# A change to a kernel

A Trainium2 kernel in Tile for eight cores. Each change is traced through the code before it is run; then its result is given, and at the end why.

## The inputs

From the reference program:

~~~python
D_MODEL = 2048
BATCH = 1
SEQ = 256
DEPTH = 1
GRID_W = 64
CTX_LEN = 256
N_HEADS_ATTN = 16
HEAD_DIM = 64
D_ATTN = N_HEADS_ATTN * HEAD_DIM
D_MIX = D_MODEL
D_CONV = D_MIX - D_ATTN
N_CONV_GROUPS = 16
CONV_WIDTH = 3
WIN_H = 8
WIN_W = 16
ROW_BLOCK = 2
D_FF = 5632
ROPE_BASE = 10000.0
EPS = 1e-6
N_MOD = 9
SPLITS = (D_ATTN, 2 * D_ATTN, 3 * D_ATTN, 3 * D_ATTN + D_CONV, 3 * D_ATTN + 2 * D_CONV)
D_IN = 3 * D_ATTN + 3 * D_CONV
kernel_name = "hybrid_na_shortconv_macaron_dit_layer"
_drawn_inputs = setup_float32
def setup_float32(seed: int = 0) -> dict:
    key = jax.random.key(0)
    ks = jax.random.split(key, 24)
    f32 = jnp.float32
    L, D = DEPTH, D_MODEL
    def nrm(k, shape, s):
        return jax.random.normal(k, shape, f32) * s
    def gain(k, shape):
        return 1.0 + 0.05 * jax.random.normal(k, shape, f32)
    return {
        "x": nrm(ks[0], (BATCH, SEQ, D), 1.0),
        "c": nrm(ks[1], (BATCH, D), 1.0),
        "ctx": nrm(ks[2], (BATCH, CTX_LEN, D), 1.0),
        "c_ctx": nrm(ks[3], (D,), 1.0),
        "w_ada": nrm(ks[4], (L, D, N_MOD * D), 0.5 * D ** -0.5),
        "b_ada": nrm(ks[5], (L, N_MOD * D), 0.02),
        "ff1_norm": gain(ks[6], (L, D)),
        "ff1_w_in": nrm(ks[7], (L, D, 2 * D_FF), D ** -0.5),
        "ff1_w_out": nrm(ks[8], (L, D_FF, D), D_FF ** -0.5),
        "mix_norm": gain(ks[9], (L, D)),
        "w_in": nrm(ks[10], (L, D, D_IN), D ** -0.5),
        "q_norm": gain(ks[11], (L, HEAD_DIM)),
        "k_norm": gain(ks[12], (L, HEAD_DIM)),
        "rpb": nrm(ks[13], (L, N_HEADS_ATTN, 2 * WIN_H - 1, 2 * WIN_W - 1), 0.1),
        "conv_w": nrm(ks[14], (L, CONV_WIDTH, D_CONV), CONV_WIDTH ** -0.5),
        "conv_b": nrm(ks[15], (L, D_CONV), 0.02),
        "out_norm_attn": gain(ks[16], (L, D_ATTN)),
        "out_norm_conv": gain(ks[17], (L, D_CONV)),
        "w_out": nrm(ks[18], (L, D_MIX, D), D_MIX ** -0.5),
        "ff2_norm": gain(ks[19], (L, D)),
        "ff2_w_in": nrm(ks[20], (L, D, 2 * D_FF), D ** -0.5),
        "ff2_w_out": nrm(ks[21], (L, D_FF, D), D_FF ** -0.5),
    }
def setup_float32(seed=0):
    import zlib
    import numpy as np
    out = dict(_drawn_inputs(seed))
    spreads = {}
    factors = {'ff1_norm': 7.116,
     'mix_norm': 2.911,
     'q_norm': 8.0,
     'k_norm': 8.0,
     'rpb': 40.716,
     'conv_b': 64.0,
     'out_norm_attn': 25.79,
     'out_norm_conv': 25.75,
     'ff2_norm': 8.0}
    for name, (base, spread) in spreads.items():
        noise = np.random.default_rng([zlib.crc32(name.encode()), seed]).standard_normal(out[name].shape)
        drawn = base * np.exp(spread * noise) if base else spread * noise
        out[name] = __import__('jax').numpy.asarray(drawn.astype(out[name].dtype))
    for name, factor in factors.items():
        out[name] = (out[name] * factor).astype(out[name].dtype)
    return out
def setup_inputs():
    return {k: jnp.asarray(v).astype(jnp.bfloat16) for k, v in setup_float32(0).items()}
~~~

## The kernel

This version passes the check below. Parts that the changes do not touch are left out, as marked.

~~~python
import numpy as np
import ml_dtypes
import concourse.bass as bass
import concourse.tile as tile
from concourse import mybir
BF = mybir.dt.bfloat16
F32 = mybir.dt.float32
F16 = mybir.dt.float16
HS = 2.0 ** -6
ALU = mybir.AluOpType
ACT = mybir.ActivationFunctionType
AX = mybir.AxisListType
GROUPS = [list(range(8))]
D = 2048
EPS = 1e-6
_ALL = ("core_a", "core_b", "hbm")
def input_shard_spec():
    return {
        "ff1_norm": (None, _ALL),
        "mix_norm": (None, _ALL),
        "ff2_norm": (None, _ALL),
        "rpb": (None, _ALL, None, None),
        "conv_w": (None, None, _ALL),
        "conv_b": (None, _ALL),
        "out_norm_attn": (None, _ALL),
        "out_norm_conv": (None, _ALL),
        "ff1_w_out": (None, _ALL, None),
    }
def _tables():
# ... lines 30 to 34 left out
    sn = np.concatenate([-np.sin(ar), np.sin(ar), -np.sin(ac), np.sin(ac)], 1)
    rope = np.stack([cs, sn], 0).astype(np.float32)
    rope = rope.reshape(2, 2, 128, 64).transpose(2, 0, 1, 3)
    qc = np.arange(64)
    st = np.clip(qc - 8, 0, 48)
# ... lines 40 to 42 left out
    mask = np.tile(m, (2, 4))[::-1]
    return np.ascontiguousarray(rope), np.ascontiguousarray(mask)
def kernel(tc, ins, outs):
    nc = tc.nc
    rope_np, mask_np = _tables()
    bf = ml_dtypes.bfloat16
    eye = np.eye(128, dtype=np.float32)
    consts = nc.inline_tensor(np.concatenate([eye, eye[::-1], mask_np], 1).astype(bf), name="cst_bf")
    eyef = nc.inline_tensor(eye, name="cst_eyef")
    ropet = nc.inline_tensor(rope_np.reshape(128, 256), name="cst_rope")
    SYNC = mybir.DependencyInfo(mybir.DependencyClass.Sync, mybir.DependencyReason.DATA)
    pid = nc.sync.partition_id()
    ET = mybir.EngineType
    with (
        tc.sbuf_pool(name="cst", bufs=1) as cp,
        tc.sbuf_pool(name="wts", bufs=1) as wp,
        tc.sbuf_pool(name="act", bufs=1) as ap,
        tc.psum_pool(name="ps", bufs=8) as pp,
        tc.manual_schedule(engines={ET.PE, ET.SP}),
    ):
        def T(shape, dt=F32, name=None, tag=None, pool=ap, **kw):
            return pool.tile(shape, dt, name=name, tag=tag or name, **kw)
        def PS(shape, dt=F32, name="bank"):
            return pp.tile(shape, dt, name=name, tag="bank")
        hist = []
        def bulk(out, in_, depth=3):
            i = nc.sync.dma_start(out=out, in_=in_)
            if len(hist) >= depth:
                tc.add_manual_dep(i.ins, hist[-depth].ins.name, SYNC, reason="throttle")
            hist.append(i)
            return i
        cs_raw = T([128, 2, 16], BF, "cs_raw")
        nc.scalar.dma_start(out=cs_raw[:, 0, :], in_=ins["c"][0].rearrange("(p k) -> p k", k=16))
        nc.scalar.dma_start(out=cs_raw[:, 1, :], in_=ins["c_ctx"].rearrange("(p k) -> p k", k=16))
        xt = [T([128, 2048], BF, f"xt{i}", tag=f"tok{i}") for i in range(2)]
        for i in range(2):
            nc.scalar.dma_start(out=xt[i][:], in_=ins["x"][0, i * 128:(i + 1) * 128, :])
        cbf = T([128, 512], BF, "cbf", pool=cp)
        nc.scalar.dma_start(out=cbf[:], in_=consts[:, :])
        ident = cbf[:, 0:128]
        anti = cbf[:, 128:256]
        eyf = T([128, 128], F32, "eyf", pool=cp)
        nc.scalar.dma_start(out=eyf[:], in_=eyef[:, :])
        mask = cbf[:, 256:512]
        par = T([32, 128], BF, "par", pool=cp)
        rows = [("ff1_norm", 0, 2), ("mix_norm", 2, 2), ("ff2_norm", 4, 2), ("out_norm_attn", 6, 1), ("out_norm_conv", 7, 1), ("conv_b", 11, 1)]
        for nm, r0, n in rows:
            nc.scalar.dma_start(out=par[r0:r0 + n, :], in_=ins[nm][0].rearrange("(r q) -> r q", q=128))
        nc.scalar.dma_start(out=par[8:11, :], in_=ins["conv_w"][0])
        bav = ins["b_ada"][0].rearrange("(j c q) -> j c q", c=16, q=128)
        wada = ins["w_ada"][0].rearrange("(p k) c -> p k c", k=16)
        ada_sb = {}
        ADA_SLOT = {1: "wq0", 0: "wq1", 2: "wm0", 4: "wm1", 3: "wm2", 5: "ada", 7: "wm0", 6: "wm1", 8: "wm2"}
        def load_ada(j):
            t = wp.tile([128, 16, 256], BF, name=f"ada{j}", tag=ADA_SLOT[j])
            for hf in range(2):
                bulk(t[:, hf * 8:(hf + 1) * 8, :], wada[:, hf * 8:(hf + 1) * 8, bass.ds(pid * 256 + j * 2048, 256)])
            ada_sb[j] = t
        load_ada(1)
        load_ada(0)
        for j in range(9):
            nc.sync.dma_start(out=par[12 + 2 * j:14 + 2 * j, :], in_=bav[j, bass.ds(pid * 2, 2), :])
        w1v = ins["ff1_w_in"][0].rearrange("(k p) (s c) -> p k s c", p=128, s=2)
        w2v = ins["ff2_w_in"][0].rearrange("(k p) (s c) -> p k s c", p=128, s=2)
        def load_ffin(v, nm):
            ts = []
            for k in range(16):
                t = wp.tile([128, 2, 704], BF, name=f"{nm}{k}", tag=f"ffin{k}")
                bulk(t[:], v[:, k, :, bass.ds(pid * 704, 704)])
                ts.append(t)
            return ts
        w1 = load_ffin(w1v, "w1_")
        xs = T([128, 2, 256], BF, "xs")
        csd = T([128, 2, 256], BF, "csd")
        nc.sync.dma_start(out=xs[:], in_=ins["x"][0].rearrange("(t p) c -> p t c", p=128)[:, :, bass.ds(pid * 256, 256)])
        nc.sync.dma_start(out=csd[:], in_=ins["ctx"][0].rearrange("(t p) c -> p t c", p=128)[:, :, bass.ds(pid * 256, 256)])
        ct = [T([128, 2048], BF, f"ct{i}", tag=f"tok{i}") for i in range(2)]
        for i in range(2):
            bulk(ct[i][:], ins["ctx"][0, i * 128:(i + 1) * 128, :])
        w1o = [wp.tile([128, 2, 2048], BF, name=f"w1o{i}", tag=f"wq{i}") for i in range(3)]
        for k in range(6):
            n = 128 if k < 5 else 64
            bulk(w1o[k // 2][:n, k % 2, :], ins["ff1_w_out"][0, k * 128:k * 128 + n, :])
        load_ada(2)
        load_ada(4)
        load_ada(3)
        wmix = [wp.tile([128, 16, 2, 128], BF, name=f"wmix{i}", tag=f"wm{i}") for i in range(3)]
        wmv = ins["w_in"][0].rearrange("(k p) (s c) -> p k s c", p=128, s=6)
        for i in range(3):
            for k in range(0, 16, 4):
                for s in range(2):
                    bulk(wmix[i][:, k:k + 4, s, :], wmv[:, k:k + 4, 2 * i + s, bass.ds(pid * 128, 128)])
        wo = wp.tile([128, 16, 256], BF, name="wo", tag="wo")
        wov = ins["w_out"][0].rearrange("(k p) c -> p k c", p=128)
        ones = T([128, 128], BF, "ones", pool=cp)
        nc.vector.memset(ones[:], 1.0)
        onesf = T([128, 128], F32, "onesf", pool=cp)
        nc.vector.memset(onesf[:], 1.0)
        ident16 = T([128, 128], F16, "ident16", pool=cp)
        nc.vector.tensor_copy(ident16[:], ident)
        csv = T([128, 16, 2], F16, "csv", pool=cp)
        for v in range(2):
            nc.scalar.activation(csv[:, :, v], cs_raw[:, v, :], ACT.Silu)
        I32 = mybir.dt.int32
        def rsqrt(dst, src, scale, bias, shape, nm):
            x = T(shape, F32, f"rqx{nm}")
            y = T(shape, F32, f"rqy{nm}")
            t = T(shape, F32, f"rqt{nm}")
            nc.vector.tensor_scalar(x[:], src, scale, bias, ALU.mult, ALU.add)
            nc.vector.tensor_scalar(t[:].bitcast(I32), x[:].bitcast(I32), 1, None, ALU.logical_shift_right)
            nc.vector.tensor_scalar(y[:].bitcast(I32), t[:].bitcast(I32), -1, 0x5F3759DF, ALU.mult, ALU.add)
            for it in range(3):
                nc.vector.tensor_tensor(t[:], y[:], y[:], ALU.mult)
                nc.vector.scalar_tensor_tensor(t[:], t[:], -0.5, x[:], ALU.mult, ALU.mult)
                nc.vector.scalar_tensor_tensor(dst if it == 2 else y[:], t[:], 1.5, y[:], ALU.add, ALU.mult)
        def norm_T(tiles, nm):
            xT = T([128, 16, 256], F16, f"{nm}nT", tag=f"{nm}nT")
            for i, t in enumerate(tiles):
                ss = T([128, 1], F32, f"{nm}ss{i}")
                junk = T([128, 2048], BF, f"junk{nm}{i}", tag="snd0")
                nc.scalar.activation(junk[:], t[:], ACT.Square, accum_out=ss[:])
                rs = T([128, 1], F32, f"{nm}rs{i}")
                rsqrt(rs[:], ss[:], 1.0 / D, EPS, [128, 1], f"{nm}{i}")
                t16 = t[:].bitcast(F16)
                nc.vector.tensor_scalar(t16, t[:], rs[:], None, ALU.mult)
                for g in range(2):
                    ps = PS([128, 8, 128], F16)
                    for k in range(8):
                        kk = g * 8 + k
                        nc.tensor.transpose(ps[:, k, :], t16[:, kk * 128:(kk + 1) * 128], ident16[:])
                    (nc.vector.tensor_copy if g else nc.scalar.copy)(xT[:, g * 8:(g + 1) * 8, i * 128:(i + 1) * 128], ps[:])
            return xT
        xnT = norm_T(xt, "x")
        pps = PS([128, 32], BF)
        nc.tensor.transpose(pps[:, :30], par[:30, :], ident[:30, :30])
        pt = T([128, 32], F32, "pt", pool=cp)
        nc.vector.tensor_copy(pt[:, :30], pps[:, :30])
        pb1 = T([128, 18], F32, "pb1", pool=cp)
        nc.vector.tensor_scalar(pb1[:], pt[:, 12:30], 1.0, None, ALU.add)
        def ada_mm(j):
            ps = PS([128, 2, 2], F32)
            for h in range(2):
                for k in range(16):
                    nc.tensor.matmul(ps[:, h, :], lhsT=ada_sb[j][:, k, h * 128:(h + 1) * 128], rhs=csv[:, k, :], start=(k == 0), stop=(k == 15))
            return ps
        def bias2(j, b=None):
            src = pt[:, 12 + 2 * j:14 + 2 * j] if b is None else b[:, 2 * j:2 * j + 2]
            return src.unsqueeze(2).to_broadcast([128, 2, 2])
        def ada_scale(j, grow, dst, mul=1.0):
            ps = ada_mm(j)
            t = T([128, 2, 2], F32, f"adat{j}")
            nc.vector.tensor_tensor(t[:], ps[:], bias2(j, pb1), ALU.add)
            g = pt[:, grow:grow + 2].unsqueeze(2).to_broadcast([128, 2, 2])
            if mul != 1.0:
                nc.vector.scalar_tensor_tensor(dst, t[:], float(mul), g, ALU.mult, ALU.mult)
            else:
                nc.vector.tensor_tensor(dst, t[:], g, ALU.mult)
        def ada_shift(j, dst):
            ps = ada_mm(j)
            nc.vector.tensor_tensor(dst, ps[:], bias2(j), ALU.add)
        def ada_gate(j, dst, mul):
            ps = ada_mm(j)
            nc.vector.tensor_tensor(dst, ps[:], bias2(j), ALU.add)
            if mul != 1.0:
                nc.vector.tensor_scalar(dst, dst, mul, None, ALU.mult)
        def ag(out, in_, pat, stream=None, extra=()):
            pairs = [(out, in_, pat)] + list(extra)
            with tc.collective(replica_groups=GROUPS, shared_outs=[o for o, _, _ in pairs], sems=1, stream=stream) as cc:
                (recv,) = cc.sems
                n = 0
                for o, i, p in pairs:
                    n += cc.remote_dma_broadcast_einops(o, i, remote_sem=recv, repeat=p, sizes={"a": 4, "p": 16} if "(a p)" in p else None)
                cc.wait_inc(recv, n, acquire=[o for o, _, _ in pairs])
        def a2a(out, in_, stream=None):
            with tc.collective(replica_groups=GROUPS, shared_outs=[out], sems=1, stream=stream) as cc:
                (recv,) = cc.sems
                n = cc.remote_dma_broadcast_einops(out, in_, remote_sem=recv, rearrange="R p S f -> S p R f")
                cc.wait_inc(recv, n, acquire=[out])
        m1s = T([128, 2, 4], F32, "m1s")
        m1 = T([128, 8, 2, 4], F32, "m1")
        ada_scale(1, 0, m1s[:, :, 0:2])
        ada_shift(0, m1s[:, :, 2:4])
        ag(m1[:].rearrange("p r h c -> p r (h c)"), m1s[:].rearrange("p h c -> p (h c)"), "R p f -> S p R f")
        def modulate_k(dst, src, mods, k, v):
            nc.vector.tensor_scalar(dst, src, mods[:, k // 2, k % 2, v:v + 1], mods[:, k // 2, k % 2, 2 + v:3 + v], ALU.mult, ALU.add)
        def lhs_in(w, k, f):
            c = f * 128 if f < 5 else (768 + (f - 5) * 128 if f < 10 else 640)
            return w[k][:].rearrange("p s c -> p (s c)")[:, c:c + 128]
        hx = xnT
        hidx = T([128, 6, 256], F16, "hidx")
        hidc = T([128, 6, 256], F16, "hidc")
        def silu_to(src, n, nm, p=128):
            t = T([128, n], F32, nm, tag={"s5x": "s50", "s5c": "s51"}.get(nm, nm))
            nc.scalar.activation(t[:p], src, ACT.Silu)
            return t
        def swiglu(dst, s, lo, hi):
            nc.vector.scalar_tensor_tensor(dst[0:64], lo, HS, s[0:64], ALU.mult, ALU.mult)
            if hi is not None:
                nc.vector.scalar_tensor_tensor(dst[64:128], hi, HS, s[64:128], ALU.mult, ALU.mult)
        banks = [PS([128, 512], F32) for _ in range(6)]
        for k in range(16):
            modulate_k(hx[:, k, :], xnT[:, k, :], m1, k, 0)
            for i in range(5):
                nc.tensor.matmul(banks[i][:, 0:256], lhsT=lhs_in(w1, k, i), rhs=hx[:, k, :], start=(k == 0), stop=(k == 15), skip_group_check=True)
                nc.tensor.matmul(banks[i][:, 256:512], lhsT=lhs_in(w1, k, 5 + i), rhs=hx[:, k, :], start=False, stop=(k == 15), skip_group_check=True)
            nc.tensor.matmul(banks[5][:, 0:256], lhsT=lhs_in(w1, k, 10), rhs=hx[:, k, :], start=(k == 0), stop=(k == 15), skip_group_check=True)
        prev = banks[5][64:128, 0:256]
        s5 = silu_to(banks[5][0:64, 0:256], 256, "s5x", 64)
        for i in range(5):
            s = silu_to(banks[i][:, 0:256], 256, f"sil{i % 2}")
            swiglu(hidx[:, i, :], s, prev, banks[i][0:64, 256:512])
            prev = banks[i][64:128, 256:512]
        swiglu(hidx[:, 5, :], s5, prev, None)
        cnT = norm_T(ct, "c")
        hc = cnT
        for k in range(16):
            modulate_k(hc[:, k, :], cnT[:, k, :], m1, k, 1)
        class FFIn:
            def __init__(self, w, h, n, nm):
                self.w, self.h, self.n, self.nm = w, h, n, nm
                ps = PS([128, n], F32)
                for k in range(16):
                    nc.tensor.matmul(ps[:], lhsT=lhs_in(w, k, 10), rhs=h(k), start=(k == 0), stop=(k == 15))
                self.prev = ps[64:128, :]
                self.s5 = silu_to(ps[0:64, :], n, f"s5{nm}", 64)
            def pair(self, i, dst, dst5):
                n = self.n
                ps = PS([128, 2, n], F32)
                for s in range(2):
                    for k in range(16):
                        nc.tensor.matmul(ps[:, s, :], lhsT=lhs_in(self.w, k, 5 * s + i), rhs=self.h(k), start=(k == 0), stop=(k == 15))
                s = silu_to(ps[:, 0, :], n, f"sil{i % 2}")
                swiglu(dst, s, self.prev, ps[0:64, 1, :])
                self.prev = ps[64:128, 1, :]
                if i == 4:
                    swiglu(dst5, self.s5, self.prev, None)
        ffc = FFIn(w1, lambda k: hc[:, k, :], 256, "c")
        ffc.pair(0, hidc[:, 0, :], None)
        class FF2In:
            def __init__(self, w, h, n, nm):
                self.w, self.h, self.n, self.nm = w, h, n, nm
                ps = PS([128, n + 1], F32)
                for k in range(16):
                    nc.tensor.matmul(ps[:], lhsT=lhs_in(w, k, 10), rhs=h[:, k, 0:n + 1], start=(k == 0), stop=(k == 15))
                self.ps0 = ps
            def begin(self, rb):
                n, self.rb, ps = self.n, rb, self.ps0
                bi = T([128, 1], F32, f"ffb5{self.nm}")
                nc.scalar.copy(bi[:], ps[:, n:n + 1])
                t = T([128, n], F32, f"fft5{self.nm}", tag="cgs")
                nc.vector.tensor_tensor(t[:], ps[:, 0:n], rb, ALU.mult)
                self.prev = (t[64:128], bi[64:128])
                self.s5 = T([128, n], F32, f"s5{self.nm}", tag=f"s5{self.nm[-1]}")
                nc.scalar.activation(self.s5[0:64], t[0:64], ACT.Silu, bias=bi[0:64], scale=1.0)
            def pair(self, i):
                n = self.n
                ps = PS([128, 2, n + 1], F32)
                for s in range(2):
                    for k in range(16):
                        nc.tensor.matmul(ps[:, s, :], lhsT=lhs_in(self.w, k, 5 * s + i), rhs=self.h[:, k, 0:n + 1], start=(k == 0), stop=(k == 15))
                return ps
            def finish(self, i, ps, dst, dst5):
                n = self.n
                bi = T([128, 2], F32, f"ffb{i % 3}")
# ... lines 307 to 309 left out
                s = T([128, n], F32, f"sil{i % 3}h", tag=f"sil{i % 2}")
                nc.scalar.activation(s[:], t[:, 0, :], ACT.Silu, bias=bi[:, 0:1], scale=1.0)
                nc.vector.scalar_tensor_tensor(dst[0:64], self.prev[0], self.prev[1], s[0:64], ALU.add, ALU.mult)
                nc.vector.scalar_tensor_tensor(dst[64:128], t[0:64, 1, :], bi[0:64, 1:2], s[64:128], ALU.add, ALU.mult)
                self.prev = (t[64:128, 1, :], bi[64:128, 1:2])
                if i == 4:
                    nc.vector.scalar_tensor_tensor(dst5[0:64], self.prev[0], self.prev[1], self.s5[0:64], ALU.add, ALU.mult)
        def shard_T(src, nm):
            o = T([128, 2, 256], F32, nm)
            ps = PS([128, 2, 256], BF)
            for h in range(2):
                for t in range(2):
                    nc.tensor.transpose(ps[:, h, t * 128:(t + 1) * 128], src[:, t, h * 128:(h + 1) * 128], ident)
            nc.vector.tensor_copy(o[:], ps[:])
            return o
        xTs = shard_T(xs, "xTs")
        cTs = shard_T(csd, "cTs")
        def ff1_out(hid, nm, filler=None):
            recvs = []
            for half in range(2):
                snd = T([128, 8, 256], F16, f"snd{nm}{half}", tag=f"snd{half}")
                rcv = T([128, 8, 256], F16, f"rcv{nm}{half}", tag=f"rcv{half}")
                for S in range(8):
                    d = S * 2 + half
                    ps = PS([128, 256], F32)
                    for k in range(6):
                        n = 128 if k < 5 else 64
                        nc.tensor.matmul(ps[:], lhsT=w1o[k // 2][:n, k % 2, d * 128:(d + 1) * 128], rhs=hid[:n, k, :], start=(k == 0), stop=(k == 5))
                    (nc.vector.tensor_copy if S % 2 else nc.scalar.copy)(snd[:, S, :], ps[:])
                a2a(rcv[:], snd[:])
                recvs.append(rcv)
            return recvs
        def resid(dst, rcv, base, gate):
            nc.vector.tensor_tensor(rcv[:, 0:4, :], rcv[:, 0:4, :], rcv[:, 4:8, :], ALU.add)
            nc.vector.tensor_tensor(rcv[:, 0:2, :], rcv[:, 0:2, :], rcv[:, 2:4, :], ALU.add)
            nc.vector.tensor_tensor(rcv[:, 0, :], rcv[:, 0, :], rcv[:, 1, :], ALU.add)
            nc.vector.scalar_tensor_tensor(dst, rcv[:, 0, :], gate, base, ALU.mult, ALU.add)
        def stats_col(dst, srcs, n):
            m = n // 128
            ps = PS([128, m], F32)
            for t in range(m):
                for i, q in enumerate(srcs):
                    nc.tensor.matmul(ps[:, t:t + 1], lhsT=q[:, t * 128:(t + 1) * 128], rhs=ones[:, 0:1], start=(i == 0), stop=(i == len(srcs) - 1))
            nc.vector.tensor_copy(dst, ps[:])
        def rstd_cols(r8, m, nm):
            r = T([128, m], F32, f"rc{nm}")
            nc.vector.tensor_reduce(r[:], r8.rearrange("p r m -> p m r"), AX.X, ALU.add)
            rsqrt(r[:], r[:], HS * HS / D, HS * HS * EPS, [128, m], f"c{nm}")
            return r
        def bcast_cols(dst, r, m, nm):
            ps = PS([128, m, 128], F32)
            for j in range(m):
                dg = T([128, 128], F32, f"dg{j}")
                nc.vector.tensor_scalar(dg[:], eyf[:], r[:, j:j + 1], None, ALU.mult)
                nc.tensor.matmul(ps[:, j, :], lhsT=onesf[:], rhs=dg[:], start=True, stop=True)
            nc.scalar.copy(dst, ps[:])
        FT = {"x": "xnT", "c": "cnT", "f0": "tok0", "f1": "tok1"}
        def share_res(x1, gm, sh, n, nm):
            m = n // 128
            xb = T([128, 2, n + 2], F16, f"xb{nm}")
            sq = T([128, 2, n], BF, f"sq{nm}", tag="sq")
            for h in range(2):
# ... lines 372 to 375 left out
            stats_col(col[:], [sq[:, 0, :], sq[:, 1, :]], n)
            full = T([128, 8, 2, n + 2], F16, f"full{nm}", tag=FT[nm])
            r8 = T([128, 8, m], F32, f"r8{nm}")
            ag(full[:].rearrange("p r h f -> p r (h f)"), xb[:].rearrange("p h f -> p (h f)"), "R p f -> S p R f",
               extra=[(r8[:], col[:], "R p f -> S p R f")])
            return full[:].rearrange("p r h f -> p (r h) f"), rstd_cols(r8[:], m, nm)
        rx = ff1_out(hidx, "x")
        SQD = float(np.sqrt(D))
# ... lines 384 to 393 left out
        for hf in range(2):
            bulk(wo[:, hf * 8:(hf + 1) * 8, :], wov[:, hf * 8:(hf + 1) * 8, bass.ds(pid * 256, 256)])
        for i in range(1, 3):
            ffc.pair(i, hidc[:, i, :], hidc[:, 5, :])
# ... lines 398 to 400 left out
        rc = ff1_out(hidc, "c")
        w2 = load_ffin(w2v, "w2_")
        w2o = [wp.tile([128, 2, 8, 256], BF, name=f"w2o{i}", tag=f"wq{i}") for i in range(3)]
        w2l = wp.tile([128, 4, 256], BF, name="w2l", tag="w2l")
        w2ov = ins["ff2_w_out"][0].rearrange("(r f) c -> f r c", r=8)
        for k in range(5):
            bulk(w2o[k // 2][:, k % 2], w2ov[k * 128:(k + 1) * 128, :, bass.ds(pid * 256, 256)])
        for r in range(8):
            bulk(w2l[r * 16:(r + 1) * 16], ins["ff2_w_out"][0, r * 704 + 640:(r + 1) * 704, :].rearrange("(a p) c -> p a c", p=16)[:, :, bass.ds(pid * 256, 256)])
        rope = T([128, 2, 2, 64], F32, "rope", pool=cp)
        nc.gpsimd.dma_start(out=rope[:].rearrange("p a b c -> p (a b c)"), in_=ropet[:, :])
        qkg = T([128, 2, 64], BF, "qkg", pool=cp)
        nc.gpsimd.dma_start(out=qkg[:, 0, :], in_=ins["q_norm"][0].partition_broadcast(128))
        nc.gpsimd.dma_start(out=qkg[:, 1, :], in_=ins["k_norm"][0].partition_broadcast(128))
        ctab = T([128, 2, 4, 64], F32, "ctab", pool=cp)
        stab = T([128, 2, 4, 64], F32, "stab", pool=cp)
        kg8 = T([128, 2, 64], F32, "kg8", pool=cp)
        for g in range(4):
            qk = g // 2
            mul = 1.0 if qk == 0 else 8.0
            for tt in range(2):
                nc.vector.scalar_tensor_tensor(ctab[:, tt, g, :], rope[:, 0, tt, :], mul, qkg[:, qk, :], ALU.mult, ALU.mult)
                so = stab[:, tt, g, :].rearrange("p (b j i) -> p b j i", b=2, j=2)
                si = rope[:, 1, tt, :].rearrange("p (b j i) -> p b j i", b=2, j=2)
                gi = qkg[:, qk, :].rearrange("p (b j i) -> p b j i", b=2, j=2)
                for j in range(2):
                    nc.vector.scalar_tensor_tensor(so[:, :, j, :], si[:, :, j, :], mul, gi[:, :, 1 - j, :], ALU.mult, ALU.mult)
        for g in range(2):
            nc.vector.tensor_scalar(kg8[:, g, :], qkg[:, 1, :], 8.0, None, ALU.mult)
        bias = T([128, 2, 2, 256], BF, "bias", pool=cp)
        rp = ins["rpb"]
        for qt in range(2):
            for h in range(2):
                for a in range(2):
                    off = h * 465 + (7 - (2 * qt + 1 - a)) * 31 + 15 - 63
                    src = bass.AP(rp[:].tensor if hasattr(rp, "__getitem__") else rp, off, [[1, 64], [31, 4], [1, 64]])
                    nc.gpsimd.dma_start(out=bias[a * 64:(a + 1) * 64, qt, h, :].rearrange("p (r c) -> p r c", r=4), in_=src)
                nc.vector.tensor_tensor(bias[:, qt, h, :], bias[:, qt, h, :], mask, ALU.add)
        qT = T([128, 256], F16, "qT")
        kT = T([128, 512], F16, "kT")
        vv = T([128, 4, 128], BF, "vv")
        SCD = 64 * EPS
        def head_rstd(src, ng, nm):
            sq = T([128, ng * 64], F32, f"hsq{nm}", tag=f"ta{nm[-1]}")
            nc.scalar.activation(sq[:], src, ACT.Square)
            ss = T([128, ng], F32, f"hss{nm}")
            nc.vector.tensor_reduce(ss[:], sq[:].rearrange("p (g d) -> p g d", d=64), AX.X, ALU.add)
            rsqrt(ss[:], ss[:], 1.0, SCD, [128, ng], f"h{nm}")
            return ss
        bcol = T([128, 5], F32, "bcol")
        psb = PS([128, 5], F32)
        for j, (h, s) in enumerate([(hmx, 0), (hmx, 1), (hmx, 2)]):
            for k in range(16):
                nc.tensor.matmul(psb[:, j:j + 1], lhsT=wmix[s // 2][:, k, s % 2, :], rhs=h[:, k, 256:257], start=(k == 0), stop=(k == 15))
# ... lines 455 to 457 left out
        qkn = []
        for tt in range(2):
            ps = PS([128, 384], F32)
            for k in range(16):
                lh = hmx[:, k, tt * 128:(tt + 1) * 128]
                nc.tensor.matmul(ps[:, 0:256], lhsT=lh, rhs=wmix[0][:, k, :, :], start=(k == 0), stop=(k == 15), skip_group_check=True)
                nc.tensor.matmul(ps[:, 256:384], lhsT=lh, rhs=wmix[1][:, k, 0, :], start=False, stop=(k == 15), skip_group_check=True)
            qkv = T([128, 384], F32, f"qkv{tt}")
            nc.vector.scalar_tensor_tensor(qkv[:], ps[:], rcx[:, tt:tt + 1], brow[:].rearrange("p a b -> p (a b)"), ALU.mult, ALU.add)
            nc.scalar.copy(vv[:, tt, :], qkv[:, 256:384])
            rs = head_rstd(qkv[:, 0:256], 4, f"x{tt}")
            t1 = T([128, 256], F32, f"t1_{tt}", tag=f"tb{tt}")
            t2 = T([128, 256], F32, f"t2_{tt}", tag=f"tc{tt}")
            nc.vector.tensor_tensor(t1[:], qkv[:, 0:256], ctab[:, tt].rearrange("p g d -> p (g d)"), ALU.mult)
            pv = qkv[:, 0:256].rearrange("p (g j i) -> p g j i", j=2, i=16)
            t2v = t2[:].rearrange("p (g j i) -> p g j i", j=2, i=16)
            sv = stab[:, tt].rearrange("p g (b j i) -> p (g b) j i", j=2, i=16)
            for j in range(2):
                nc.vector.tensor_tensor(t2v[:, :, j, :], pv[:, :, 1 - j, :], sv[:, :, j, :], ALU.mult)
            nc.vector.tensor_tensor(t1[:], t1[:], t2[:], ALU.add)
            o = T([128, 256], F16, f"qkn{tt}")
            nc.vector.tensor_tensor(o[:].rearrange("p (g d) -> p g d", d=64), t1[:].rearrange("p (g d) -> p g d", d=64), rs[:].unsqueeze(2).to_broadcast([128, 4, 64]), ALU.mult)
            qkn.append(o)
# ... lines 481 to 490 left out
        for s in range(3):
# ... lines 492 to 494 left out
            ct3.append(t)
        for tt in range(2):
            ps = PS([128, 2, 128], F16)
            for g in range(2):
                nc.tensor.transpose(ps[:, g, :], qkn[tt][:, g * 128:(g + 1) * 128], ident16[:])
            nc.scalar.copy(qT[:, tt * 128:(tt + 1) * 128], ps[:, 0, :])
            nc.scalar.copy(kT[:, tt * 128:(tt + 1) * 128], ps[:, 1, :])
        zp = T([128, 258], F32, "zp", tag="xs")
        nc.vector.memset(zp[:], 0.0)
        nc.scalar.activation(ct3[1][:], ct3[1][:], ACT.Identity, bias=cb[:, 1:2], scale=1.0)
        nc.vector.scalar_tensor_tensor(zp[:, 1:257], ct3[2][:], cb[:, 2:3], ct3[1][:], ALU.add, ALU.mult)
        yc = T([128, 256], F32, "yc")
        nc.vector.tensor_scalar(yc[:], zp[:, 0:256], pt[:, 8:9], pt[:, 11:12], ALU.mult, ALU.add)
        nc.vector.scalar_tensor_tensor(yc[:], zp[:, 1:257], pt[:, 9:10], yc[:], ALU.mult, ALU.add)
        nc.vector.scalar_tensor_tensor(yc[:], zp[:, 2:258], pt[:, 10:11], yc[:], ALU.mult, ALU.add)
        nc.vector.scalar_tensor_tensor(yc[:], ct3[0][:], cb[:, 0:1], yc[:], ALU.add, ALU.mult)
        csq = T([128, 256], BF, "csq")
        nc.scalar.activation(csq[:], yc[:], ACT.Square)
        ccol = T([128, 2], F32, "ccol")
        cvs = T([128, 256], BF, "cvs")
        nc.vector.tensor_scalar(cvs[:], yc[:], pt[:, 7:8], None, ALU.mult)
        cvf = T([128, 8, 256], BF, "cvf", tag="snd0")
        c8 = T([128, 8, 2], F32, "c8")
# ... lines 518 to 530 left out
        kcn = []
        for tt in range(2):
            ps = PS([128, 256], F32)
            for k in range(16):
# ... lines 535 to 550 left out
        for tt in range(2):
# ... lines 552 to 558 left out
        prt = {}
        def score(qt, h):
            ps = PS([128, 512], F32)
            nc.tensor.matmul(ps[:, 0:256], lhsT=anti, rhs=bias[:, qt, h, :], start=True, stop=False)
# ... lines 563 to 574 left out
            return pr
        def attn_out(qt, prs):
            pts = []
            for h in range(2):
# ... lines 579 to 614 left out
        SQC = float(np.sqrt(1024.0))
# ... lines 616 to 685 left out
~~~

## The check

Each version is built for the chip and then run in the instruction-level simulator with its race detector on. The run must end, and the outputs must be finite and agree with the reference within bounds. A version can fail by a data race, a semaphore race, a deadlock, NaN or inf, wrong values, a read of memory that it has not written, or a refusal by the build. The simulator fills memory that was never written with NaN and refuses most reads of bytes that still belong to an earlier tile. Tile gives a tile its slot at its first write; tiles of one tag take their slots in the order in which the code first writes them, while other ready work may be reordered; a deadlock over slots is found when the kernel is built.

## Change 1, to the kernel above

~~~diff
--- before.py
+++ after.py
@@ -58,7 +58,7 @@
         tc.sbuf_pool(name="wts", bufs=1) as wp,
         tc.sbuf_pool(name="act", bufs=1) as ap,
         tc.psum_pool(name="ps", bufs=8) as pp,
-        tc.manual_schedule(engines={ET.PE, ET.SP}),
+        tc.manual_schedule(engines={ET.PE, ET.SP, ET.Pool}),
     ):
         def T(shape, dt=F32, name=None, tag=None, pool=ap, **kw):
             return pool.tile(shape, dt, name=name, tag=tag or name, **kw)
@@ -78,17 +78,12 @@
         for i in range(2):
             nc.scalar.dma_start(out=xt[i][:], in_=ins["x"][0, i * 128:(i + 1) * 128, :])
         cbf = T([128, 512], BF, "cbf", pool=cp)
-        nc.scalar.dma_start(out=cbf[:], in_=consts[:, :])
+        nc.gpsimd.dma_start(out=cbf[:], in_=consts[:, :])
         ident = cbf[:, 0:128]
         anti = cbf[:, 128:256]
-        eyf = T([128, 128], F32, "eyf", pool=cp)
-        nc.scalar.dma_start(out=eyf[:], in_=eyef[:, :])
         mask = cbf[:, 256:512]
         par = T([32, 128], BF, "par", pool=cp)
         rows = [("ff1_norm", 0, 2), ("mix_norm", 2, 2), ("ff2_norm", 4, 2), ("out_norm_attn", 6, 1), ("out_norm_conv", 7, 1), ("conv_b", 11, 1)]
-        for nm, r0, n in rows:
-            nc.scalar.dma_start(out=par[r0:r0 + n, :], in_=ins[nm][0].rearrange("(r q) -> r q", q=128))
-        nc.scalar.dma_start(out=par[8:11, :], in_=ins["conv_w"][0])
         bav = ins["b_ada"][0].rearrange("(j c q) -> j c q", c=16, q=128)
         wada = ins["w_ada"][0].rearrange("(p k) c -> p k c", k=16)
         ada_sb = {}
@@ -99,26 +94,35 @@
                 bulk(t[:, hf * 8:(hf + 1) * 8, :], wada[:, hf * 8:(hf + 1) * 8, bass.ds(pid * 256 + j * 2048, 256)])
             ada_sb[j] = t
         load_ada(1)
+        for cc in range(2):
+            nc.sync.dma_start(out=par[12 + 9 * cc:21 + 9 * cc, :], in_=bav[:, bass.ds(pid * 2 + cc, 1), :].rearrange("j c q -> j (c q)"))
         load_ada(0)
-        for j in range(9):
-            nc.sync.dma_start(out=par[12 + 2 * j:14 + 2 * j, :], in_=bav[j, bass.ds(pid * 2, 2), :])
+        for nm, r0, n in rows:
+            nc.gpsimd.dma_start(out=par[r0:r0 + n, :], in_=ins[nm][0].rearrange("(r q) -> r q", q=128))
+        nc.gpsimd.dma_start(out=par[8:11, :], in_=ins["conv_w"][0])
+        eyf = T([128, 128], F32, "eyf", pool=cp)
+        nc.gpsimd.dma_start(out=eyf[:], in_=eyef[:, :])
         w1v = ins["ff1_w_in"][0].rearrange("(k p) (s c) -> p k s c", p=128, s=2)
         w2v = ins["ff2_w_in"][0].rearrange("(k p) (s c) -> p k s c", p=128, s=2)
-        def load_ffin(v, nm):
+        def load_ffin(v, nm, hook=None):
             ts = []
             for k in range(16):
+                if hook:
+                    hook(k)
                 t = wp.tile([128, 2, 704], BF, name=f"{nm}{k}", tag=f"ffin{k}")
                 bulk(t[:], v[:, k, :, bass.ds(pid * 704, 704)])
                 ts.append(t)
             return ts
-        w1 = load_ffin(w1v, "w1_")
+        ct = [T([128, 2048], BF, f"ct{i}", tag=f"rcv{i}") for i in range(2)]
+        def ctx_hook(k):
+            if k in (6, 9):
+                i = (k - 6) // 3
+                bulk(ct[i][:], ins["ctx"][0, i * 128:(i + 1) * 128, :])
+        w1 = load_ffin(w1v, "w1_", ctx_hook)
         xs = T([128, 2, 256], BF, "xs")
         csd = T([128, 2, 256], BF, "csd")
         nc.sync.dma_start(out=xs[:], in_=ins["x"][0].rearrange("(t p) c -> p t c", p=128)[:, :, bass.ds(pid * 256, 256)])
         nc.sync.dma_start(out=csd[:], in_=ins["ctx"][0].rearrange("(t p) c -> p t c", p=128)[:, :, bass.ds(pid * 256, 256)])
-        ct = [T([128, 2048], BF, f"ct{i}", tag=f"tok{i}") for i in range(2)]
-        for i in range(2):
-            bulk(ct[i][:], ins["ctx"][0, i * 128:(i + 1) * 128, :])
         w1o = [wp.tile([128, 2, 2048], BF, name=f"w1o{i}", tag=f"wq{i}") for i in range(3)]
         for k in range(6):
             n = 128 if k < 5 else 64
@@ -145,19 +149,24 @@
             nc.scalar.activation(csv[:, :, v], cs_raw[:, v, :], ACT.Silu)
         I32 = mybir.dt.int32
         def rsqrt(dst, src, scale, bias, shape, nm):
+            m = shape[1]
             x = T(shape, F32, f"rqx{nm}")
             y = T(shape, F32, f"rqy{nm}")
             t = T(shape, F32, f"rqt{nm}")
-            nc.vector.tensor_scalar(x[:], src, scale, bias, ALU.mult, ALU.add)
+            nc.vector.tensor_scalar(x[:], src, 256.0 * scale, 256.0 * bias, ALU.mult, ALU.add)
             nc.vector.tensor_scalar(t[:].bitcast(I32), x[:].bitcast(I32), 1, None, ALU.logical_shift_right)
             nc.vector.tensor_scalar(y[:].bitcast(I32), t[:].bitcast(I32), -1, 0x5F3759DF, ALU.mult, ALU.add)
-            for it in range(3):
-                nc.vector.tensor_tensor(t[:], y[:], y[:], ALU.mult)
-                nc.vector.scalar_tensor_tensor(t[:], t[:], -0.5, x[:], ALU.mult, ALU.mult)
-                nc.vector.scalar_tensor_tensor(dst if it == 2 else y[:], t[:], 1.5, y[:], ALU.add, ALU.mult)
-        def norm_T(tiles, nm):
-            xT = T([128, 16, 256], F16, f"{nm}nT", tag=f"{nm}nT")
-            for i, t in enumerate(tiles):
+            for off in (-3.0, -12.0):
+                o = dst if off == -12.0 else y[:]
+                if m <= 2:
+                    for c in range(m):
+                        nc.vector.scalar_tensor_tensor(t[:, c:c + 1], y[:, c:c + 1], y[:, c:c + 1], x[:, c:c + 1], ALU.mult, ALU.mult)
+                else:
+                    nc.vector.tensor_tensor(t[:], y[:], y[:], ALU.mult)
+                    nc.vector.tensor_tensor(t[:], t[:], x[:], ALU.mult)
+                nc.vector.scalar_tensor_tensor(o, t[:], off, y[:], ALU.add, ALU.mult)
+        def norm_T(xT, i, t, nm):
+            if True:
                 ss = T([128, 1], F32, f"{nm}ss{i}")
                 junk = T([128, 2048], BF, f"junk{nm}{i}", tag="snd0")
                 nc.scalar.activation(junk[:], t[:], ACT.Square, accum_out=ss[:])
@@ -171,8 +180,10 @@
                         kk = g * 8 + k
                         nc.tensor.transpose(ps[:, k, :], t16[:, kk * 128:(kk + 1) * 128], ident16[:])
                     (nc.vector.tensor_copy if g else nc.scalar.copy)(xT[:, g * 8:(g + 1) * 8, i * 128:(i + 1) * 128], ps[:])
-            return xT
-        xnT = norm_T(xt, "x")
+        xnT = T([128, 16, 256], F16, "xnT")
+        cnT = T([128, 16, 256], F16, "cnT")
+        for i in range(2):
+            norm_T(xnT, i, xt[i], "x")
         pps = PS([128, 32], BF)
         nc.tensor.transpose(pps[:, :30], par[:30, :], ident[:30, :30])
         pt = T([128, 32], F32, "pt", pool=cp)
@@ -186,7 +197,7 @@
                     nc.tensor.matmul(ps[:, h, :], lhsT=ada_sb[j][:, k, h * 128:(h + 1) * 128], rhs=csv[:, k, :], start=(k == 0), stop=(k == 15))
             return ps
         def bias2(j, b=None):
-            src = pt[:, 12 + 2 * j:14 + 2 * j] if b is None else b[:, 2 * j:2 * j + 2]
+            src = (pt[:, 12:30] if b is None else b[:]).rearrange("p (c j) -> p j c", c=2)[:, j]
             return src.unsqueeze(2).to_broadcast([128, 2, 2])
         def ada_scale(j, grow, dst, mul=1.0):
             ps = ada_mm(j)
@@ -223,6 +234,35 @@
         ada_scale(1, 0, m1s[:, :, 0:2])
         ada_shift(0, m1s[:, :, 2:4])
         ag(m1[:].rearrange("p r h c -> p r (h c)"), m1s[:].rearrange("p h c -> p (h c)"), "R p f -> S p R f")
+        rope = T([128, 2, 2, 64], F32, "rope", pool=cp)
+        nc.gpsimd.dma_start(out=rope[:].rearrange("p a b c -> p (a b c)"), in_=ropet[:, :])
+        qkg = T([128, 2, 64], BF, "qkg", pool=cp)
+        nc.gpsimd.dma_start(out=qkg[:, 0, :], in_=ins["q_norm"][0].partition_broadcast(128))
+        nc.gpsimd.dma_start(out=qkg[:, 1, :], in_=ins["k_norm"][0].partition_broadcast(128))
+        ctab = T([128, 2, 4, 64], F32, "ctab", pool=cp)
+        stab = T([128, 2, 4, 64], F32, "stab", pool=cp)
+        kg8 = T([128, 2, 64], F32, "kg8", pool=cp)
+        for g in range(4):
+            qk = g // 2
+            mul = 1.0 if qk == 0 else 8.0
+            for tt in range(2):
+                nc.vector.scalar_tensor_tensor(ctab[:, tt, g, :], rope[:, 0, tt, :], mul, qkg[:, qk, :], ALU.mult, ALU.mult)
+                so = stab[:, tt, g, :].rearrange("p (b j i) -> p b j i", b=2, j=2)
+                si = rope[:, 1, tt, :].rearrange("p (b j i) -> p b j i", b=2, j=2)
+                gi = qkg[:, qk, :].rearrange("p (b j i) -> p b j i", b=2, j=2)
+                for j in range(2):
+                    nc.vector.scalar_tensor_tensor(so[:, :, j, :], si[:, :, j, :], mul, gi[:, :, 1 - j, :], ALU.mult, ALU.mult)
+        for g in range(2):
+            nc.vector.tensor_scalar(kg8[:, g, :], qkg[:, 1, :], 8.0, None, ALU.mult)
+        bias = T([128, 2, 2, 256], BF, "bias", pool=cp)
+        rp = ins["rpb"]
+        for qt in range(2):
+            for h in range(2):
+                for a in range(2):
+                    off = h * 465 + (7 - (2 * qt + 1 - a)) * 31 + 15 - 63
+                    src = bass.AP(rp[:].tensor if hasattr(rp, "__getitem__") else rp, off, [[1, 64], [31, 4], [1, 64]])
+                    nc.gpsimd.dma_start(out=bias[a * 64:(a + 1) * 64, qt, h, :].rearrange("p (r c) -> p r c", r=4), in_=src)
+                nc.vector.tensor_tensor(bias[:, qt, h, :], bias[:, qt, h, :], mask, ALU.add)
         def modulate_k(dst, src, mods, k, v):
             nc.vector.tensor_scalar(dst, src, mods[:, k // 2, k % 2, v:v + 1], mods[:, k // 2, k % 2, 2 + v:3 + v], ALU.mult, ALU.add)
         def lhs_in(w, k, f):
@@ -241,11 +281,16 @@
                 nc.vector.scalar_tensor_tensor(dst[64:128], hi, HS, s[64:128], ALU.mult, ALU.mult)
         banks = [PS([128, 512], F32) for _ in range(6)]
         for k in range(16):
+            if k in (9, 12):
+                i = (k - 9) // 3
+                norm_T(cnT, i, ct[i], "c")
             modulate_k(hx[:, k, :], xnT[:, k, :], m1, k, 0)
             for i in range(5):
                 nc.tensor.matmul(banks[i][:, 0:256], lhsT=lhs_in(w1, k, i), rhs=hx[:, k, :], start=(k == 0), stop=(k == 15), skip_group_check=True)
                 nc.tensor.matmul(banks[i][:, 256:512], lhsT=lhs_in(w1, k, 5 + i), rhs=hx[:, k, :], start=False, stop=(k == 15), skip_group_check=True)
             nc.tensor.matmul(banks[5][:, 0:256], lhsT=lhs_in(w1, k, 10), rhs=hx[:, k, :], start=(k == 0), stop=(k == 15), skip_group_check=True)
+        for k in range(16):
+            modulate_k(cnT[:, k, :], cnT[:, k, :], m1, k, 1)
         prev = banks[5][64:128, 0:256]
         s5 = silu_to(banks[5][0:64, 0:256], 256, "s5x", 64)
         for i in range(5):
@@ -253,10 +298,7 @@
             swiglu(hidx[:, i, :], s, prev, banks[i][0:64, 256:512])
             prev = banks[i][64:128, 256:512]
         swiglu(hidx[:, 5, :], s5, prev, None)
-        cnT = norm_T(ct, "c")
         hc = cnT
-        for k in range(16):
-            modulate_k(hc[:, k, :], cnT[:, k, :], m1, k, 1)
         class FFIn:
             def __init__(self, w, h, n, nm):
                 self.w, self.h, self.n, self.nm = w, h, n, nm
@@ -407,35 +449,6 @@
             bulk(w2o[k // 2][:, k % 2], w2ov[k * 128:(k + 1) * 128, :, bass.ds(pid * 256, 256)])
         for r in range(8):
             bulk(w2l[r * 16:(r + 1) * 16], ins["ff2_w_out"][0, r * 704 + 640:(r + 1) * 704, :].rearrange("(a p) c -> p a c", p=16)[:, :, bass.ds(pid * 256, 256)])
-        rope = T([128, 2, 2, 64], F32, "rope", pool=cp)
-        nc.gpsimd.dma_start(out=rope[:].rearrange("p a b c -> p (a b c)"), in_=ropet[:, :])
-        qkg = T([128, 2, 64], BF, "qkg", pool=cp)
-        nc.gpsimd.dma_start(out=qkg[:, 0, :], in_=ins["q_norm"][0].partition_broadcast(128))
-        nc.gpsimd.dma_start(out=qkg[:, 1, :], in_=ins["k_norm"][0].partition_broadcast(128))
-        ctab = T([128, 2, 4, 64], F32, "ctab", pool=cp)
-        stab = T([128, 2, 4, 64], F32, "stab", pool=cp)
-        kg8 = T([128, 2, 64], F32, "kg8", pool=cp)
-        for g in range(4):
-            qk = g // 2
-            mul = 1.0 if qk == 0 else 8.0
-            for tt in range(2):
-                nc.vector.scalar_tensor_tensor(ctab[:, tt, g, :], rope[:, 0, tt, :], mul, qkg[:, qk, :], ALU.mult, ALU.mult)
-                so = stab[:, tt, g, :].rearrange("p (b j i) -> p b j i", b=2, j=2)
-                si = rope[:, 1, tt, :].rearrange("p (b j i) -> p b j i", b=2, j=2)
-                gi = qkg[:, qk, :].rearrange("p (b j i) -> p b j i", b=2, j=2)
-                for j in range(2):
-                    nc.vector.scalar_tensor_tensor(so[:, :, j, :], si[:, :, j, :], mul, gi[:, :, 1 - j, :], ALU.mult, ALU.mult)
-        for g in range(2):
-            nc.vector.tensor_scalar(kg8[:, g, :], qkg[:, 1, :], 8.0, None, ALU.mult)
-        bias = T([128, 2, 2, 256], BF, "bias", pool=cp)
-        rp = ins["rpb"]
-        for qt in range(2):
-            for h in range(2):
-                for a in range(2):
-                    off = h * 465 + (7 - (2 * qt + 1 - a)) * 31 + 15 - 63
-                    src = bass.AP(rp[:].tensor if hasattr(rp, "__getitem__") else rp, off, [[1, 64], [31, 4], [1, 64]])
-                    nc.gpsimd.dma_start(out=bias[a * 64:(a + 1) * 64, qt, h, :].rearrange("p (r c) -> p r c", r=4), in_=src)
-                nc.vector.tensor_tensor(bias[:, qt, h, :], bias[:, qt, h, :], mask, ALU.add)
         qT = T([128, 256], F16, "qT")
         kT = T([128, 512], F16, "kT")
         vv = T([128, 4, 128], BF, "vv")
~~~

### Trace

1. The hunks, in order.
- `manual_schedule` gains `ET.Pool`.
- `cbf`, the `par` rows, `conv_w` and `eyf` move from the scalar queue to the gpsimd queue; `eyf` is created later.
- `b_ada` reaches `par` rows 12..29 in two DMAs of nine rows instead of nine DMAs of two.
- `ct` moves from tags `tok0/1` to `rcv0/1` and is loaded by `ctx_hook` among the `w1` loads.
- `rsqrt` gets a factor 256, two iterations, and a column path for `m <= 2`.
- `norm_T` handles one tile and takes the destination; `xnT` and `cnT` are created outside it.
- `bias2` indexes a `(c j)` layout.
- The rope, `qkg`, `ctab`, `stab`, `kg8` and `bias` block moves to just after the first `ag`.
- The context norm moves to k = 9 and 12 of the `banks` loop, and its modulate to just after that loop.

2. `par` layout. `bav` is `(j c q)` with c=16, q=128. For cc=0 the source `bav[:, bass.ds(pid * 2 + cc, 1), :]` is [9,1,128], merged to [9,128]; the destination is `par[12:21]`. For cc=1 it is `par[21:30]`. Row 12+9*cc+j therefore holds chunk j, half cc. Rows 0..7 and 11 come from `rows` and 8..10 from `conv_w`, so all 30 rows that the transpose `par[:30, :]` reads are written. At pid=7, cc=1 the index is 15, the last of 16. The DMA destinations are disjoint partitions, and dtypes are BF on both sides.

3. Do the readers follow the new layout? `pt[:, 12:30]` viewed as `"p (c j) -> p j c"` with c=2 gives j of extent 9; `[:, j]` leaves [128,2] at columns 12+j and 21+j. For j=8 those are 20 and 29, matching step 2. `pb1` is [128,18] with the same ordering, so `b[:]` gives columns j and 9+j. After `unsqueeze(2)` the broadcast is [128,2,2], as `ps` is. The printed users all go through `bias2`. A direct use of the old columns in an omitted line cannot be excluded.

4. `rsqrt` algebra. Let X = 256x, and y0 the bit-trick estimate of X^-0.5. The first pass gives t = y0²X and y = (t-3)y0 = -2·n1, n1 being the Newton result y0(1.5-0.5t). The second gives t = 4·n1²X and dst = (4·n1²X - 12)(-2·n1) = 8·n1(3 - n1²X) = 16·n2. Since n2 ≈ 1/(16·sqrt(x)), dst ≈ 1/sqrt(x), positive. The sign cancels over the two passes. Error goes from about 3.4e-2 to 1.8e-3 and then about 5e-6, far below BF or F16 rounding. The integer multiply-add is rounded in fp32 (the Trainium skill, "VectorE: DVE Perf Modes", says integer operands are exact only below 2^24). That costs about 1e-5 in the seed, which Newton absorbs.

5. `rsqrt` operands. The column form has in0 = `y[:, c:c + 1]`, scalar the same column, in1 = `x[:, c:c + 1]`: F32 [128,1] in SBUF, one start quadrant. For m=1 (norm) c is 0; for m=2 (`rstd_cols` over 256 tokens) c is 0, 1. For `head_rstd` with ng=4 the two `tensor_tensor` instructions run instead. Is a same-engine scalar read after its write ordered? The DVE drain alone does not order it, but Tile tracks the `y` write and the scalar read and puts in the wait. In `rsqrt(r[:], r[:], ...)`, src is consumed into `x` before dst is written in the last instruction, so the alias is harmless.

6. `ct` on `rcv`. `ct` is 2048×2 = 4096 bytes per partition; the printed `rcv` tile is 8×256×2 = 4096, so the tag does not grow. Order of first writes for tag `rcv0`: `ct0` by `bulk` at hook k=6, then `rcvx0` by the first a2a in `ff1_out(hidx, "x")`. Last readers of `ct0` are the transposes of `t16` at loop k=9, before that a2a in code. Could a peer's remote write land while `ct0` is still being read? `a2a` names `out` in `shared_outs` and acquires it in `wait_inc`, so the write is a tracked access of `rcvx0`, whose slot exists only after `ct0` is released; the peers' sends are behind that collective's ready signal. The kernel's `cvf`, gathered into the `snd0` slot of `junk`, is the same pattern.

7. SP order. The queue runs ada1, par, ada0, w1_0..5, ct0, w1_6..8, ct1, w1_9..15, xs, csd, w1o. None of the DMAs before `w1o` waits on a slot: wq0, wq1, ffin0..15 and rcv0/1 are all first uses. Throttle edges point only to `hist[-3]`, an earlier transfer. `w1o` into wq0 waits for `ada_mm(1)`, which needs only ada1, `csv` and earlier work. No cycle there.

8. PE order and banks. PE runs the transposes of `ct0` in front of the matmuls of k=9, and those of `ct1` in front of k=12. With banks[0..5] open, 6 of 8 slots are held. `norm_T(cnT, 0, ...)` first-writes two F16 tiles of 8×128×2 = 2048 bytes, one bank each: eight held. At k=12 the g=0 transpose needs one back. Who frees it? The ACT copy for g=0 of i=0, and the DVE copy for g=1, both into `cnT`. Neither needs the open accumulations nor any later PE work. ACT and DVE also have `modulate_k` for k=9..11, which depend on `xnT` and `m1` only. So the slots come back. After the loop `FFIn` needs another bank, and the same two are free.

9. Do the transposes disturb the open groups? The Trainium skill's PSUM page says a transpose clears `has_written` over its own 2 KiB bank. The norm tiles are in other banks than banks[0..5], so the next `start=False` matmul still accumulates. Within a bank, k=0 has `start=True` on columns 0:256 and then `start=False` on 256:512, unchanged.

10. `cnT` contents. At k=9 columns 0:128 of all 16 chunks are written, at k=12 columns 128:256. `modulate_k(cnT[:, k, :], ...)` runs after both, in place, with v=1, reading m1 columns 1 and 3. Then `hc = cnT`, modulated once; the old modulate is deleted, so nothing is scaled twice. Names give the tags `xnT` and `cnT`, which `FT` still uses. `junk` tiles x0, x1, c0, c1 precede `sndx0` on tag `snd0`.

11. Variable leakage: the `i` set at k=9 or 12 is overwritten by `for i in range(5)` and used before that only for `norm_T`. `load_ffin(w2v, "w2_")` has hook None.

12. Pool in program order. The queue begins with cbf, par rows, conv_w, eyf, whatever the first `ag` puts there, then rope, qkg, and eight `bias` DMAs. The moved DMAs read only inputs and constants into fresh `cp` tiles, so none waits for a slot. Could a fixed Pool order hold a collective behind something later? Each core has the same program, sends precede their `wait_inc` in each printed helper, and the printed slot releases that the collectives wait for lie earlier in the code than the reuse. Later collectives are partly omitted, so their streams cannot be checked.

13. The moved block. `mask` reads `cbf`, written by the first Pool DMA. `ctab` and `stab` read `rope` and `qkg`, whose writers precede them. `bias` offsets: the largest is h=1, qt=0, a=1, 465+217+15-63 = 634, last element 634+63+93+63 = 853 of 930; the smallest start, h=0, qt=1, a=0, is 124-48 = 76. In bounds. `eyf` is written before `bcast_cols` reads it. All the moved gpsimd DMAs keep their dtype.

14. Weighing. No printed line shows a fault. The riskiest new access is the remote write of `rcvx0` into the slot `ct0` held; `shared_outs=[out]` in `a2a`, after the k=9 transposes, closes it. Residual risk is Pool's fixed order against collectives in omitted lines. The forecast is a pass.

Verdict before the run: it passes the check (chance of passing: 83 in 100).

### Result

The version passed the check.

## Why change 1 passed

A near version read memory that it had not written, or went out of bounds:

~~~text
concourse.bass_interp.WorkerFailure: Worker process crashed during simulation: 1 (exit code 1), 2 (exit code 1), 3 (exit code 1), 4 (exit code 1), 5 (exit code 1), 6 (exit code 1), 7 (exit code 1), 8 (exit code 1)
Worker 1 raised ValueError: par_119: access pattern [[256, 9], [1, 256]] at element offset 1536, with 2-byte elements, spans bytes [0, 512) of each partition, counted from the tensor's first byte there, but the tensor's bytes there are [0, 256). On trn2 a run past the end does not wrap into the next partition: it lands on whatever is allocated after the tensor in the same one. Keep the access inside the tensor, or allocate one tensor that covers the whole range
[cut]
~~~

From that version to this one:

~~~diff
--- before.py
+++ after.py
@@ -95,5 +95,6 @@
             ada_sb[j] = t
         load_ada(1)
-        nc.sync.dma_start(out=par[12:30, :].rearrange("(j c) q -> j c q", c=2), in_=bav[:, bass.ds(pid * 2, 2), :])
+        for cc in range(2):
+            nc.sync.dma_start(out=par[12 + 9 * cc:21 + 9 * cc, :], in_=bav[:, bass.ds(pid * 2 + cc, 1), :].rearrange("j c q -> j (c q)"))
         load_ada(0)
         for nm, r0, n in rows:
@@ -197,5 +198,5 @@
             return ps
         def bias2(j, b=None):
-            src = pt[:, 12 + 2 * j:14 + 2 * j] if b is None else b[:, 2 * j:2 * j + 2]
+            src = (pt[:, 12:30] if b is None else b[:]).rearrange("p (c j) -> p j c", c=2)[:, j]
             return src.unsqueeze(2).to_broadcast([128, 2, 2])
         def ada_scale(j, grow, dst, mul=1.0):
~~~

The place that could most easily break is the merged `b_ada` load into `par`, a tile with one 128-element BF row (256 bytes) per partition.

The near version wrote `par[12:30, :].rearrange("(j c) q -> j c q", c=2)`. Its dim 0 steps two rows and its `c` dim steps one row, merged into a 256-element run. The message prints exactly this: `[[256, 9], [1, 256]]` at element offset 1536, which is 12 × 128. Bytes [0, 512) therefore meet a row of [0, 256).

The message says that a run past the end of the row does not wrap into the next partition. The Trainium skill's SBUF and DMA pages give the rule behind it: partitions come from dim 0 alone, and a later whole-row step stays in the same partition.

Here `par[12 + 9 * cc:21 + 9 * cc, :]` has nine partitions in dim 0 and 128 elements in the row. Row 12 + 9·cc + j then holds chunk j, half cc. The `bias2` view `"p (c j) -> p j c"` reads columns 12+j and 21+j, which matches. The starting kernel's nine `par[12 + 2 * j:14 + 2 * j, :]` loads also used dim 0 only.

On a chip the near form would likely overwrite what is allocated after `par` and leave odd rows unwritten (not run).

The trace in hindsight. The forecast was right. Steps 2 and 3 decide it: nine rows per DMA, columns 12+j and 21+j, 20 and 29 for j=8, all recount correctly. Step 2 checked shape and disjointness but did not name the dim 0 rule that the near version broke, and step 14 ranked the `rcvx0` slot as the riskiest instead. Step 8 is false in one detail: `modulate_k` is `nc.vector.tensor_scalar`, so it is DVE work only and gives ACT nothing to do; the slots come back all the same. Steps 3, 12 and 14 lean on omitted lines, and neither the ready signal nor the gather of `cvf` in step 6 is printed. Step 12's `wait_inc` by default executes nothing itself. The result settles, for the simulator, the doubts about Pool order, omitted readers of `pt`, and `ct` sharing `rcv0` and `rcv1`.

To carry over. When several small DMAs into an SBUF tile are merged into one, check that the tile side takes its partitions from dim 0 alone and that the run fits one row; then check that every reader follows the new row order.
